# A change to a kernel

A Trainium2 kernel in Tile. Each change is traced through the code before it is run; then its result is given, and at the end why.

## The inputs

From the reference program:

~~~python
D_MODEL = 1024
BATCH = 1
SEQ = 512
DEPTH = 1
CHUNK = 64
Q_BLOCK = 128
N_META = 16
SB_HEADS = 8
SB_HEAD_DIM = 64
GLA_HEADS = 4
GLA_HEAD_DK = 128
GLA_HEAD_DV = 256
GATE_RANK = 16
GATE_TAU = 16.0
D_FF = 2816
CONV_W = 3
N_BRANCHES = 2
EPS = 1e-6
SB_WIDTH = SB_HEADS * SB_HEAD_DIM
GLA_K_WIDTH = GLA_HEADS * GLA_HEAD_DK
GLA_V_WIDTH = GLA_HEADS * GLA_HEAD_DV
IN_WIDTHS = (SB_WIDTH, SB_WIDTH, SB_WIDTH, GLA_K_WIDTH, GLA_K_WIDTH, GLA_V_WIDTH, GLA_V_WIDTH, GATE_RANK, N_BRANCHES * D_MODEL)
IN_TOTAL = 3 * SB_WIDTH + 2 * GLA_K_WIDTH + 2 * GLA_V_WIDTH + GATE_RANK + N_BRANCHES * D_MODEL
kernel_name = "hybrid_stickbreak_gla_convffn_block"
_drawn_inputs = setup_inputs
def setup_inputs(seed: int = 0) -> dict:
    key = jax.random.key(seed)
    ks = jax.random.split(key, 20)
    f32 = jnp.float32
    def nrm(k, shape, scale):
        return jax.random.normal(k, shape, f32) * scale
    def gain(k, n):
        return 1.0 + 0.02 * jax.random.normal(k, (DEPTH, n), f32)
    return {
        "x": nrm(ks[0], (BATCH, SEQ, D_MODEL), 1.0),
        "meta_tokens": nrm(ks[1], (N_META, D_MODEL), 1.0),
        "norm_mix_pre": gain(ks[2], D_MODEL),
        "w_in": nrm(ks[3], (DEPTH, D_MODEL, IN_TOTAL), D_MODEL ** -0.5),
        "w_gk_up": nrm(ks[4], (DEPTH, GATE_RANK, GLA_K_WIDTH), GATE_RANK ** -0.5),
        "b_gk": nrm(ks[5], (DEPTH, GLA_K_WIDTH), 0.1),
        "gla_head_norm": gain(ks[6], GLA_HEAD_DV),
        "w_sb_out": nrm(ks[7], (DEPTH, SB_WIDTH, D_MODEL), SB_WIDTH ** -0.5),
        "w_gla_out": nrm(ks[8], (DEPTH, GLA_V_WIDTH, D_MODEL), GLA_V_WIDTH ** -0.5),
        "w_o": nrm(ks[9], (DEPTH, D_MODEL, D_MODEL), D_MODEL ** -0.5),
        "norm_mix_post": gain(ks[10], D_MODEL),
        "norm_ffn_pre": gain(ks[11], D_MODEL),
        "w_ffn_up": nrm(ks[12], (DEPTH, D_MODEL, D_FF), D_MODEL ** -0.5),
        "w_ffn_gate": nrm(ks[13], (DEPTH, D_MODEL, D_FF), D_MODEL ** -0.5),
        "conv_w": nrm(ks[14], (DEPTH, CONV_W, D_FF), CONV_W ** -0.5),
        "conv_b": nrm(ks[15], (DEPTH, D_FF), 0.02),
        "w_ffn_down": nrm(ks[16], (DEPTH, D_FF, D_MODEL), D_FF ** -0.5),
        "norm_ffn_post": gain(ks[17], D_MODEL),
    }
def setup_inputs(seed=0):
    import zlib
    import numpy as np
    out = dict(_drawn_inputs(seed))
    spreads = {}
    factors = {'gla_head_norm': 4.892,
     'norm_mix_post': 3.547,
     'norm_ffn_pre': 3.407,
     'conv_b': 4.79,
     'norm_ffn_post': 4.973}
    for name, (base, spread) in spreads.items():
        noise = np.random.default_rng([zlib.crc32(name.encode()), seed]).standard_normal(out[name].shape)
        drawn = base * np.exp(spread * noise) if base else spread * noise
        out[name] = __import__('jax').numpy.asarray(drawn.astype(out[name].dtype))
    for name, factor in factors.items():
        out[name] = (out[name] * factor).astype(out[name].dtype)
    return out
~~~

## The kernel

This version passes the check below. Parts that the changes do not touch are left out, as marked.

~~~python
import math
from contextlib import ExitStack
import concourse.bass as bass
import concourse.tile as tile
from concourse import mybir
from concourse.masks import make_identity
from concourse._compat import with_exitstack
F32 = mybir.dt.float32
F32R = mybir.dt.float32r
I32 = mybir.dt.int32
AF = mybir.ActivationFunctionType
ALU = mybir.AluOpType
PSUM = bass.MemoryType.PSUM
P = 128
D = 1024
KT = D // P
NM = 16
SEQ = 512
T = NM + SEQ
SPLIT = 272
T0 = 14
TQ = T - T0
ALL = ((0, SPLIT), (SPLIT, T))
LATE = ((T0, SPLIT), (SPLIT, T))
OUTS = ((0, SPLIT - T0), (SPLIT - T0, TQ))
FFNS = ((0, 256), (256, TQ))
SBH, SBD = 8, 64
GH, GK, GV = 4, 128, 256
RANK = 16
FF = 2816
FT = FF // P
EPS = 1e-6
SET_LN_EXP = 6
C_SBQ, C_SBK, C_SBV = 0, 512, 1024
C_GQ, C_GK, C_GV, C_GR, C_LR = 1536, 2048, 2560, 3584, 4608
C_MSB, C_MGLA = 4624, 5648
WIDTHS = (KT, GV // P, KT, KT, (NM - T0) * KT, 4 * FT)
CHUNKS = [(0, 128), (128, 128), (256, 128), (384, 128), (512, 16)]
WARM = 6
GA = 3
CUT = (8, 16)
EARLY = 3
WIDE, LEVELS = (64, 32), (16, 8, 4, 2, 1)
@with_exitstack
def block_kernel(ctx: ExitStack, tc: tile.TileContext, by_feature, x, meta_tokens, norm_mix_pre, w_in, w_gk_up, b_gk,
                 gla_head_norm, w_sb_out, w_gla_out, w_o, norm_mix_post, norm_ffn_pre, w_ffn_up,
                 w_ffn_gate, conv_w, conv_b, w_ffn_down, norm_ffn_post, out):
    nc = tc.nc
    pe, act, dve, pool, sp = nc.tensor, nc.scalar, nc.vector, nc.gpsimd, nc.sync
    x = x[0]
    out = out[0]
    w_in, w_gk_up, w_sb_out, w_gla_out, w_o = w_in[0], w_gk_up[0], w_sb_out[0], w_gla_out[0], w_o[0]
    w_up, w_gate, w_down = w_ffn_up[0], w_ffn_gate[0], w_ffn_down[0]
    conv_w = conv_w[0]
    psm = ctx.enter_context(tc.tile_pool(name="psm", bufs=2, space=PSUM))
    pss = ctx.enter_context(tc.tile_pool(name="pss", bufs=2, space=PSUM))
    cst = ctx.enter_context(tc.tile_pool(name="cst", bufs=1))
    wp = ctx.enter_context(tc.tile_pool(name="wp", bufs=3))
    def mmt(name):
        return psm.tile([P, 1024], F32, tag="mm", name=name)
    def pst(name, tag="s"):
        return pss.tile([P, 512], F32, tag=tag, name=name)
    def f32(ap):
        return ap.bitcast(F32)
    last_raw = [None]
    def load_w(src, nk, name, hi_out=None, lo_out=None, lo_eng=pool, into=None):
        ncol = src.shape[-1]
        raw = wp.tile([P, nk, ncol], F32, tag="raw", name=f"raw_{name}")
        sp.dma_start(raw, src)
        last_raw[0] = raw
        if hi_out is None:
            hi_out = (into or wp).tile([P, nk, ncol], F32R, tag="wh", name=f"wh_{name}", bufs=2)
            lo_out = (into or wp).tile([P, nk, ncol], F32R, tag="wl", name=f"wl_{name}", bufs=2)
        act.copy(hi_out, raw)
        lo_eng.tensor_tensor(out=lo_out, in0=raw, in1=f32(hi_out), op=ALU.subtract)
        return hi_out, lo_out
    def cols(w, c0, n=P):
        return w[:, c0 : c0 + n].rearrange("(k p) m -> p k m", p=P)
    def wrows(w, k0, nk, c0, c1):
        return w[k0 * P : (k0 + nk) * P, c0:c1].rearrange("(k p) m -> p k m", p=P)
    def proj(w, xh, xl, segs, name, apart=False):
        wh, wl = w
        nk, m = wh.shape[1], wh.shape[2]
        (l0, l1), (_, l2) = segs
        pt = mmt(f"pt_{name}")
        segs = [(pt[:m, 512 - l1 + l0 : 512], l0, l1), (pt[:m, 512 : 512 + l2 - l1], l1, l2)]
        steps = [(k, a, b) for k in range(nk) for a, b in ((wh, xh), (wh, xl), (wl, xh))]
        for grp in ([[s] for s in segs] if apart else [segs]):
            for n, (k, a, b) in enumerate(steps):
                for dst, lo, hi in grp:
                    pe.matmul(dst, a[:, k, :], b[:, k, lo:hi], start=n == 0, stop=n == len(steps) - 1)
        return pt[:m, 512 - l1 + l0 : 512 + l2 - l1]
    last_exp = [None]
    def rstd_of(pl, ss, n, name, between=None):
        shp = list(ss.shape)
        r0 = pl.tile(shp, F32, tag=f"rs_r{shp[1]}", name=f"r0_{name}")
        act.activation(r0, ss, AF.Ln, scale=1.0 / n, bias=epst[: shp[0]])
        last_exp[0] = act.activation(r0, r0, AF.Exp, scale=-0.5)
        v = pl.tile(shp, F32, tag=f"rs_v{shp[1]}", name=f"v_{name}")
        dve.tensor_scalar(out=v, in0=ss, scalar1=-0.5 / n, scalar2=-0.5 * EPS, op0=ALU.mult, op1=ALU.add)
        if between:
            between()
        a = pl.tile(shp, F32, tag=f"rs_a{shp[1]}", name=f"a_{name}")
        if shp[1] == 1:
            dve.tensor_scalar(out=a, in0=v, scalar1=r0, scalar2=r0, op0=ALU.mult, op1=ALU.mult)
        else:
            dve.tensor_tensor(out=a, in0=r0, in1=r0, op=ALU.mult)
            dve.tensor_tensor(out=a, in0=a, in1=v, op=ALU.mult)
        dve.scalar_tensor_tensor(out=a, in0=a, scalar=1.5, in1=r0, op0=ALU.add, op1=ALU.mult)
        return a
    last_low = [None]
    def split(hi, lo, src):
        act.copy(hi, src)
        last_low[0] = dve.tensor_tensor(out=lo, in0=src, in1=f32(hi), op=ALU.subtract)
    def split_v(hi, lo, src):
        dve.tensor_copy(hi, src)
        dve.tensor_tensor(out=lo, in0=src, in1=f32(hi), op=ALU.subtract)
    def tables(n):
        return act.add_instruction(mybir.InstLoadActFuncSet(
            act_func_set_id=n, name=nc.get_next_instruction_name(), engine=mybir.EngineType.Activation, ins=[], outs=[]))
    def sigmoid(pl, x, m, nm, bufs=1, tag="lse", out=None):
        e = pl.tile(list(x.shape), F32, tag=tag, name=f"lse{nm}", bufs=bufs)
        act.activation(e, x, AF.Abs)
        if m is not None:
            dve.tensor_scalar(out=m, in0=x, scalar1=0.0, scalar2=None, op0=ALU.min)
        act.activation(e, e, AF.Exp, scale=-1.0)
        act.activation(e, e, AF.Ln, bias=1.0)
        if m is not None:
            dve.tensor_tensor(out=e, in0=m, in1=e, op=ALU.subtract)
        else:
            dve.scalar_tensor_tensor(out=e, in0=x, scalar=0.0, in1=e, op0=ALU.min, op1=ALU.subtract)
        out = e if out is None else out
        act.activation(out, e, AF.Exp)
        return out
    epst = cst.tile([P, 1], F32, name="epst")
    dve.memset(epst, EPS)
    tables(SET_LN_EXP)
    ident = cst.tile([P, P], F32, name="ident")
    make_identity(nc, ident)
    tri = cst.tile([P, P], F32R, name="tri")
    neg1 = cst.tile([P, P], F32R, name="neg1")
    ucum = cst.tile([P, P], F32, name="ucum")
    bf = cst.tile([P, sum(WIDTHS)], F32, name="bf")
    gT, ghT, g1T, g2T, mT, cw = (bf[:, sum(WIDTHS[:i]) : sum(WIDTHS[: i + 1])] for i in range(len(WIDTHS)))
    mT = mT.rearrange("p (t k) -> p t k", k=KT)
    cw = cw.rearrange("p (r m) -> p r m", m=FT)
    p1 = ExitStack()
    ph = p1.enter_context(tc.tile_pool(name="ph", bufs=1))
    hnh = ph.tile([P, KT, T], F32R, name="hnh")
    hnl = ph.tile([P, KT, T], F32R, name="hnl")
    last_yg = [None]
    last_hi = [None]
    def split_g(pl, hi, lo, src, g, nm, lo_eng=dve):
        y = pl.tile([P, *src.shape[1:]], F32, tag="yg", name=f"yg{nm}", bufs=4)
        last_yg[0] = dve.tensor_tensor(out=y, in0=src, in1=g.unsqueeze(2).broadcast_to(list(src.shape)), op=ALU.mult)
        last_hi[0] = act.copy(hi, y)
        return lo_eng.tensor_tensor(out=lo, in0=y, in1=f32(hi), op=ALU.subtract)
    def diagonal(pl, r, n, nm):
        d = pl.tile([P, P], F32, tag="dr", name=f"dr{nm}", bufs=2)
        dve.tensor_scalar(out=d[:n, :n], in0=ident[:n, :n], scalar1=r, scalar2=None, op0=ALU.mult)
        return d[:n, :n]
    with tc.tile_pool(name="p0", bufs=2, side="right") as p0:
        xts = {i: p0.tile([P, D], F32, name=f"xt{i}", bufs=1) for i in range(1, 5)}
        gbc = p0.tile([P, D], F32, name="gbc", bufs=1)
        xm = p0.tile([P, P], F32, name="xm", bufs=1)
        sp.dma_start(xts[1], x[0:P, :])
        sp.dma_start(gbc, norm_mix_pre[0].partition_broadcast(P))
        sp.dma_start(xts[2], x[P : 2 * P, :])
        sp.dma_start(xm, meta_tokens.rearrange("t (k p) -> (t k) p", p=P))
        sp.dma_start(bf, by_feature)
        def warm(n, nm):
            tp = pst(f"warm{nm}", "z")
            for _ in range(n):
                pe.matmul(tp[:, :P], ident, ident, start=True, stop=True)
        warm(10, 0)
        same = p0.tile([P, P], F32, name="same", bufs=1)
        pool.memset(same, 1.0)
        sv = same.rearrange("p (t k) -> p t k", k=KT)
        pool.affine_select(out=sv, in_=sv, compare_op=ALU.is_ge, fill=0.0, base=0, pattern=[[-KT, NM], [0, KT]], channel_multiplier=1)
        sel = pool.affine_select(out=sv, in_=sv, compare_op=ALU.is_ge, fill=0.0, base=KT - 1, pattern=[[KT, NM], [0, KT]], channel_multiplier=-1)
        def stats(i, after=None):
            xt = xts.get(i, xm)
            junk = p0.tile([P, D], F32, tag="junk", name=f"junk{i}", bufs=1)
            ss = p0.tile([P, 1], F32, tag="ss", name=f"ss{i}")
            with tc.issue_after(after.ins) if after else ExitStack():
                act.activation(junk[:, : xt.shape[1]], xt, AF.Square, accum_out=ss)
            if not i:
                tp = pst("ssm")
                pe.matmul(tp[:, :1], same, ss, start=True, stop=True)
                ss = tp[:, :1]
            return diagonal(p0, rstd_of(p0, ss, D, f"in{i}"), P, f"in{i}")
        def turned(i, dr):
            if not i:
                tp = pst("tpm")
                last_tp[0] = pe.matmul(tp[:, :P], xm, dr, start=True, stop=True)
                split_g(p0, hnh[:, :, :NM], hnl[:, :, :NM], tp[:, :P].rearrange("p (t k) -> p k t", k=KT), gT, "m")
                return
            t = slice(NM + (i - 1) * P, NM + i * P)
            for b in range(2):
                tp = pst(f"tp{i}_{b}", "sz"[i % 2])
                for k in range(4):
                    c = (4 * b + k) * P
                    last_tp[0] = pe.matmul(tp[:, k * P : (k + 1) * P], xgs[i][:, c : c + P], dr, start=True, stop=True)
                ks = slice(4 * b, 4 * b + 4)
                tp = tp.rearrange("p (k t) -> p k t", k=4)
                last_hi[0] = act.copy(hnh[:, ks, t], tp)
                last_yg[0] = dve.tensor_tensor(out=hnl[:, ks, t], in0=tp, in1=f32(hnh[:, ks, t]), op=ALU.subtract)
        xgs = {}
        def gained_x(i):
            xgs[i] = p0.tile([P, D], F32, tag="xg", name=f"xg{i}")
            return dve.tensor_tensor(out=xgs[i], in0=xts[i], in1=gbc, op=ALU.mult)
        last_tp = [None]
        gained_x(1)
        d1 = stats(1)
        gained_x(2)
        d2 = stats(2, last_exp[0])
        turned(1, d1)
        d0 = stats(0, last_exp[0])
        turned(2, d2)
        with tc.issue_after(last_exp[0].ins):
            first = {"k": load_w(cols(w_in, C_GK), KT, "gk0", lo_eng=dve)}
        for i in (3, 4):
            sp.dma_start(xts[i], x[(i - 1) * P : i * P, :])
        turned(0, d0)
        with tc.issue_after(last_tp[0].ins):
            warm(WARM, 1)
        first_half = last_hi[0], last_yg[0]
        with tc.issue_after(first_half[0].ins), tc.issue_after(first_half[1].ins):
            first["q"] = load_w(cols(w_in, C_GQ), KT, "gq0", lo_eng=dve)
            gained_x(3)
            d3 = stats(3)
            gained_x(4)
            d4 = stats(4)
        turned(3, d3)
        turned(4, d4)
    p2 = ExitStack()
    po_ = p2.enter_context(tc.tile_pool(name="po_", bufs=1, side="right"))
    oh = po_.tile([P, 8, TQ], F32R, name="oh")
    ol = po_.tile([P, 8, TQ], F32R, name="ol")
    pst_ = p2.enter_context(tc.tile_pool(name="stg", bufs=1, side="right"))
    def sb_proj(j):
        r = []
        for nm, c0 in (("k", C_SBK), ("q", C_SBQ), ("v", C_SBV)):
            t = pst_.tile([P, T], F32, tag=nm, name=f"raw_{nm}{j}")
            act.copy(t, proj(load_w(cols(w_in, c0 + j * P), KT, f"s{nm}{j}"), hnh, hnl, ALL, f"s{nm}{j}"))
            r.append(t)
        return r
    with ExitStack() as pgs:
        pgc = pgs.enter_context(tc.tile_pool(name="pgc", bufs=1))
        G = pgc.tile([P, 5, 512], F32, name="G")
        with tc.tile_pool(name="plr", bufs=2) as plr:
            wst = plr.tile([P, KT, 48], F32R, name="wst", bufs=1)
            pool.memset(f32(wst), 0.0)
            rlr = plr.tile([P, KT, RANK], F32, name="rlr", bufs=1)
            sp.dma_start(rlr, cols(w_in, C_LR, RANK))
            with tc.issue_after(last_exp[0].ins):
                act.copy(wst[:, :, 0:RANK], rlr)
            with ExitStack():
                wst_lo = pool.tensor_tensor(out=wst[:, :, 32 : 32 + RANK], in0=rlr, in1=f32(wst[:, :, 0:RANK]), op=ALU.subtract)
            wg = plr.tile([P, 512], F32R, name="wg", bufs=1)
            pool.memset(f32(wg), 0.0)
            rwg = plr.tile([RANK, 512], F32, name="rwg", bufs=1)
            sp.dma_start(rwg, w_gk_up)
            with tc.issue_after(last_yg[0].ins):
                for q in (0, 32, 96):
                    dve.tensor_copy(wg[q : q + RANK, :], rwg)
                dve.tensor_tensor(out=wg[64 : 64 + RANK, :], in0=rwg, in1=f32(wg[0:RANK, :]), op=ALU.subtract)
            bbc = plr.tile([P, 512], F32, name="bbc", bufs=1)
            sp.dma_start(bbc, b_gk[0].partition_broadcast(P))
            gst = plr.tile([P, T], F32R, name="gst", bufs=1)
            pool.memset(f32(gst), 0.0)
            for lo, hi in ALL:
                lr = pst(f"lr{lo}", "z")[:, : hi - lo]
                for k in range(KT):
                    for b, xx in enumerate((hnh, hnl)):
                        pe.matmul(lr[:48], wst[:, k, :], xx[:, k, lo:hi], start=k == 0 and b == 0, stop=k == KT - 1 and b == 1)
                act.copy(gst[0:RANK, lo:hi], lr[0:RANK])
                act.copy(gst[64 : 64 + RANK, lo:hi], lr[0:RANK])
                act.copy(gst[96 : 96 + RANK, lo:hi], lr[32 : 32 + RANK])
                dve.tensor_tensor(out=gst[32 : 32 + RANK, lo:hi], in0=lr[0:RANK], in1=f32(gst[0:RANK, lo:hi]), op=ALU.subtract)
            for c, (t, n) in enumerate(CHUNKS):
                pc = pst(f"pg{c}", "sz"[c % 2])
                pe.matmul(pc[:n], gst[:, t : t + n], wg, start=True, stop=True)
                X = plr.tile([P, 512], F32, tag="X", name=f"X{c}", bufs=5)
                dve.tensor_tensor(out=X[:n], in0=pc[:n], in1=bbc[:n], op=ALU.add)
                e = plr.tile([P, 512], F32, tag="e", name=f"e{c}", bufs=5)
                act.activation(e[:n], X[:n], AF.Abs)
                act.activation(e[:n], e[:n], AF.Exp, scale=-1.0)
                act.activation(e[:n], e[:n], AF.Ln, bias=1.0)
                dve.scalar_tensor_tensor(out=G[:n, c, :], in0=X[:n], scalar=0.0, in1=e[:n], op0=ALU.min, op1=ALU.subtract)
        mk = {}
        mkd = pgc.tile([P, T], F32, name="mkd")
        for h in LEVELS:
            with tc.issue_after(wst_lo.ins):
                m = pgc.tile([P, 264], F32, name=f"mk{h}")
# ... lines 296 to 301 left out
                if h <= 8:
# ... lines 303 to 305 left out
                    pool.affine_select(out=vt, in_=vt, compare_op=ALU.is_ge, fill=0.0, base=h - 1,
                                       pattern=[[2 * h, 8 // h], [0, h]], channel_multiplier=-1)
                with tc.issue_after(last_yg[0].ins):
                    dve.tensor_copy(m[:, 64:256].rearrange("p (c t) -> p c t", c=3), m[:, :64].unsqueeze(1).broadcast_to([P, 3, 64]))
                mk[h] = m
        with tc.issue_after(wst_lo.ins):
            pool.memset(mkd, 1.0)
            pool.affine_select(out=mkd[:, 512:], in_=mkd[:, 512:], compare_op=ALU.is_equal, fill=0.0, base=0,
                               pattern=[[-1, 16]], channel_multiplier=1)
        with tc.issue_after(last_yg[0].ins):
            dve.tensor_copy(mkd[:, :512].rearrange("p (c t) -> p c t", c=4), ident.unsqueeze(1).broadcast_to([P, 4, P]))
        with tc.issue_after(wst_lo.ins):
            tmpc = pgc.tile([P, P], F32, name="tmpc")
# ... lines 319 to 324 left out
        def gla_proj(h):
            r = []
            for nm, c0, sc in (("k", C_GK + h * P, 1.0), ("q", C_GQ + h * P, GK ** -0.5)):
                w = first[nm] if h == 0 else load_w(cols(w_in, c0), KT, f"g{nm}{h}")
                pt = proj(w, hnh, hnl, ALL, f"g{nm}{h}", apart=h == 0)
                t = pgc.tile([P, T], F32, tag=f"g{nm}", name=f"g{nm}{h}", bufs=2)
                act.mul(t, pt, sc)
                r.append(t)
            vT = pgc.tile([P, 2, T], F32, tag="gv", name=f"gv{h}", bufs=2)
            for u in range(2):
                pt = proj(load_w(cols(w_in, C_GV + (2 * h + u) * P), KT, f"gv{h}_{u}", lo_eng=pool if h or u else dve), hnh, hnl, ALL, f"gv{h}_{u}")
                act.copy(vT[:, u, :], pt)
            return (*r, vT)
        pg = pgs.enter_context(tc.tile_pool(name="pg", bufs=1))
        kts = [pg.tile([P, T], F32, name=f"kt{i}") for i in range(2)]
        for kt in kts:
            pool.memset(kt, 0.0)
        def gla(h, k, q, vT):
            pt = mmt(f"cum{h}")
            for c, (t, n) in enumerate(CHUNKS):
                pe.matmul(pt[:, t : t + n], G[:n, c, h * P : (h + 1) * P], ucum[:n, :n], start=True, stop=True)
            cum = pg.tile([P, T], F32, tag="cum", name=f"cum{h}", bufs=1)
            act.copy(cum, pt[:, :T])
            attT = pg.tile([P, T], F32, tag="attT", name=f"attT{h}", bufs=1)
            pool.memset(attT, 0.0)
            pt = mmt(f"dg{h}")
            for c, (t, n) in enumerate(CHUNKS):
                pe.matmul(pt[:n, t : t + n], k[:, t : t + n], q[:, t : t + n], start=True, stop=True)
            for rows, c in ((P, slice(0, 512)), (16, slice(512, T))):
                dve.copy_predicated(attT[:rows, c], mkd[:rows, c].bitcast(I32), pt[:rows, c])
            def factors(lv, n, kt):
                nb = n // (2 * lv)
                cv = cum[:, :n].rearrange("p (b l) -> p b l", l=2 * lv)
                Dt = pg.tile([P, T], F32, tag="D", name=f"D{h}_{lv}", bufs=2)
# ... lines 359 to 362 left out
                qt = pg.tile([P, 264], F32, tag="qt", name=f"qt{h}_{lv}", bufs=2)
# ... lines 364 to 395 left out
            ah = pg.tile([P, T], F32R, tag="ah", name=f"ah{h}", bufs=1)
            al = pg.tile([P, T], F32R, tag="al", name=f"al{h}", bufs=1)
            split(ah, al, attT)
            vh = pg.tile([P, 5, GV], F32R, tag="vh", name=f"vh{h}", bufs=1)
            vl = pg.tile([P, 5, GV], F32R, tag="vl", name=f"vl{h}", bufs=1)
            for c0, ncs in ((0, 2), (2, 2), (4, 1)):
                tp = pst(f"vt{h}_{c0}")
                n = CHUNKS[c0][1]
                for c in range(ncs):
                    t = CHUNKS[c0 + c][0]
                    for u in range(2):
                        pe.transpose(tp[:n, (2 * c + u) * P : (2 * c + u + 1) * P], vT[:, u, t : t + n], ident)
                tv = tp[:n, : ncs * GV].rearrange("p (c v) -> p c v", c=ncs)
                split(vh[:n, c0 : c0 + ncs, :], vl[:n, c0 : c0 + ncs, :], tv)
            eq = pg.tile([P, T], F32, tag="D", name=f"eq{h}", bufs=2)
            act.activation(eq[:, P:], cum[:, P:], AF.Exp)
            dve.tensor_tensor(out=eq[:, P:], in0=eq[:, P:], in1=q[:, P:], op=ALU.mult)
            qh = pg.tile([P, T - P], F32R, tag="qh", name=f"qh{h}", bufs=1)
            ql = pg.tile([P, T - P], F32R, tag="ql", name=f"ql{h}", bufs=1)
            split(qh, ql, eq[:, P:])
            el = pg.tile([P, 4], F32, tag="el", name=f"el{h}", bufs=2)
            cc = cum[:, :512].rearrange("p (c t) -> p c t", c=4)
            act.activation(el.unsqueeze(2), cc[:, :, P - 1 : P], AF.Exp)
            kd = pg.tile([P, T], F32, tag="D", name=f"kd{h}", bufs=2)
# ... lines 420 to 424 left out
            for c in range(4):
                pe.transpose(tp[:, c * P : (c + 1) * P], kd[:, c * P : (c + 1) * P], ident)
            kh = pg.tile([P, 512], F32R, tag="kh", name=f"kh{h}", bufs=1)
            kl = pg.tile([P, 512], F32R, tag="kl", name=f"kl{h}", bufs=1)
            split(kh, kl, tp)
            ob = pg.tile([P, 5, GV], F32, tag="ob", name=f"ob{h}", bufs=1)
            ss = pg.tile([P, 5], F32, tag="ss", name=f"gss{h}", bufs=2)
            dve.memset(ss, 1.0)
            junk = pg.tile([P, GV], F32, tag="gj", name=f"gj{h}", bufs=1)
            S = None
            for c, (t, n) in enumerate(CHUNKS):
# ... lines 436 to 444 left out
                if c < 4:
# ... lines 446 to 449 left out
                    Sn = pg.tile([P, GV], F32, tag="S", name=f"S{h}_{c}", bufs=2)
# ... lines 451 to 454 left out
                    S = Sn
                    Sh = pg.tile([P, GV], F32R, tag="Sh", name=f"Sh{h}_{c}", bufs=2)
                    Sl = pg.tile([P, GV], F32R, tag="Sl", name=f"Sl{h}_{c}", bufs=2)
                    split_v(Sh, Sl, S)
            r = rstd_of(pg, ss, GV, f"o{h}")
            sr = pg.tile([P, 2, TQ], F32, tag="sr", name=f"sr{h}", bufs=2)
            for u in (2 * h, 2 * h + 1):
                pt = proj(load_w(cols(w_in, C_GR + u * P), KT, f"gr{u}"), hnh, hnl, LATE, f"gr{u}")
                v = sr[:, u - 2 * h, :]
                act.copy(v, pt)
                e = sigmoid(pg, v, None, f"r{u}")
                dve.scalar_tensor_tensor(out=v, in0=v, scalar=ghT[:, u - 2 * h : u - 2 * h + 1], in1=e, op0=ALU.mult, op1=ALU.mult)
            for c0, ncs in ((0, 2), (2, 2), (4, 1)):
# ... lines 468 to 474 left out
                lo = max(t, T0)
                d = (slice(None), slice(2 * h, 2 * h + 2), slice(lo - T0, e - T0))
                g = pg.tile([P, 2, 256], F32, tag="gated", name=f"gated{h}_{c0}", bufs=1)[:, :, : e - lo]
                dve.tensor_tensor(out=g, in0=tp.rearrange("p (u t) -> p u t", u=2)[:, :, lo - t : e - t], in1=sr[:, :, lo - T0 : e - T0], op=ALU.mult)
# ... lines 479 to 483 left out
    pm = p1.enter_context(tc.tile_pool(name="pm", bufs=1))
    sbh = pm.tile([P, 4, T], F32R, name="sbh")
    sbl = pm.tile([P, 4, T], F32R, name="sbl")
    tg = pm.tile([P, 8, TQ], F32, name="tg")
    with tc.tile_pool(name="pa", bufs=1) as pa:
        def sb_parts(j, k, q, v):
            ks = pa.tile([P, 2, T], F32R, tag="ks", name=f"ks{j}")
            qh = pa.tile([P, 2, T], F32R, tag="qh", name=f"qh{j}")
            ql = pa.tile([P, 2, T], F32R, tag="ql", name=f"ql{j}")
# ... lines 493 to 501 left out
            vs = pa.tile([P, 5, 2, P], F32R, tag="vs", name=f"vs{j}")
            for c0, ncs, rows in ((0, 4, P), (4, 1, 16)):
                tp = pst(f"svt{j}_{c0}")
                for c in range(ncs):
                    pe.transpose(tp[:rows, c * P : (c + 1) * P], v[:, (c0 + c) * P : (c0 + c) * P + rows], ident)
                tv = tp[:rows, : ncs * P].rearrange("p (c h d) -> p c h d", c=ncs, h=2)
                split(vs[:rows, c0 : c0 + ncs, :, 0:64], vs[:rows, c0 : c0 + ncs, :, 64:128], tv)
            return ks, qh, ql, vs
        def logits(dst, w, hd, ks, qs, st):
            for i in range(2):
                pe.matmul(dst, w[0][:, hd, ks], w[1 + i][:, hd, qs], start=st and i == 0, stop=False, skip_group_check=True)
        def softplus(z, n, rows, nm, i):
            e = pa.tile([P, 512], F32, tag="e", name=f"e{nm}", bufs=2)
            act.activation(e[:rows, :n], z, AF.Abs)
            act.activation(e[:rows, :n], e[:rows, :n], AF.Exp, scale=-1.0)
            act.activation(e[:rows, :n], e[:rows, :n], AF.Ln, bias=1.0)
            v = pa.tile([P, 512], F32, tag="v", name=f"v{nm}", bufs=2)
            dve.scalar_tensor_tensor(out=v[:rows, :n], in0=z, scalar=0.0, in1=e[:rows, :n], op0=ALU.max, op1=ALU.add)
            return v
        def strict(ap, base, pattern):
            pool.affine_select(out=ap, in_=ap, compare_op=ALU.is_ge, fill=0.0, base=base, pattern=pattern, channel_multiplier=-1)
        def parts(src, tag, nm, rows, n, shape, bufs=1):
            hi = pa.tile(shape, F32R, tag=tag + "h", name=f"{tag}h{nm}", bufs=bufs)
            lo = pa.tile(shape, F32R, tag=tag + "l", name=f"{tag}l{nm}", bufs=bufs)
            split_v(hi[:rows, :n], lo[:rows, :n], src)
            return hi, lo
        def two(dst, lhs, hl, c1):
            for i in range(2):
                pe.matmul(dst, lhs, hl[i][c1], start=False, stop=False, skip_group_check=True)
        def weights(z, rows, n, nm, masks, tag, bufs, later=()):
            w = pa.tile([P, 512], F32, tag="w", name=f"w{nm}", bufs=2)
            act.activation(w[:rows, :n], z, AF.Exp)
            masks(w)
            for c, f in later:
                dve.tensor_tensor(out=w[:rows, c], in0=w[:rows, c], in1=f, op=ALU.mult)
            return parts(w[:rows, :n], tag, nm, rows, n, [P, n], bufs)
        def passed(nm, vp, rows, n, cs, tag):
            s = pst(f"s{nm}")[:, :n]
            for i in range(2):
                pe.matmul(s, neg1[:rows, :], vp[i][:rows, cs], start=i == 0, stop=i == 1)
            e = pa.tile([P, n], F32, tag=f"E{tag}", name=f"E{nm}")
            act.activation(e, s, AF.Exp)
            return e
        def sb(j, ks, qh, ql, vs):
            qk = (ks, qh, ql)
            S = slice
            o32 = pa.tile([P, T], F32, tag="o32", name=f"o32_{j}")
# ... lines 549 to 567 left out
            def mask3(w):
                w = w[:, :288].rearrange("p (h t) -> p h t", h=2)
                strict(w[:, :, :P], -1, [[0, 2], [1, P]])
                dve.tensor_tensor(out=w[:, :, P:], in0=w[:, :, P:], in1=e4, op=ALU.mult)
# ... lines 572 to 578 left out
            def add_halves(hd, src, t0, n):
                lo = pa.tile([64, 512], F32, tag="lo", name=f"lo{j}_{hd}_{t0}")
                act.copy(lo[:, :n], src[64:128])
                dve.tensor_tensor(out=o32[64 * hd : 64 * hd + 64, t0 : t0 + n], in0=src[0:64], in1=lo[:, :n], op=ALU.add)
            for hd in range(2):
                add_halves(hd, pm16[:, 16 * hd : 16 * hd + 16], 0, 16)
            for hd in range(2):
# ... lines 586 to 604 left out
                po = pst(f"po{j}_{hd}")
                first = True
                for i, t, wt in reversed(wts):
                    for b in wt:
                        pe.matmul(po[:, t - NM :], vs[:, i, hd, :], b, start=first, stop=False, skip_group_check=True)
                        first = False
                for b in w3:
                    pe.matmul(po[:, 384 - NM :], vs[:, 3, hd, :], b[:, 144 * hd : 144 * hd + 144], start=False, stop=False, skip_group_check=True)
# ... lines 613 to 616 left out
        def gated_gla(j):
            pt = proj(load_w(cols(w_in, C_MGLA + j * P), KT, f"mg{j}"), hnh, hnl, LATE, f"mg{j}")
            e = sigmoid(pa, pt, tg[:, j, :], f"g{j}")
            pt = proj(load_w(cols(w_gla_out, j * P), 8, f"go{j}"), oh, ol, OUTS, f"go{j}")
            dve.tensor_tensor(out=tg[:, j, :], in0=pt, in1=e, op=ALU.mult)
        for j in range(4):
# ... lines 623 to 630 left out
        pe_ = p2.enter_context(tc.tile_pool(name="pe_", bufs=1, side="right"))
        gates, mh, ml = {}, {}, {}
        def gate_sb(j):
            gates[j] = pe_.tile([P, TQ], F32, tag=f"mh{j}", name=f"gate{j}")
            m = pe_.tile([P, TQ], F32, tag=f"ml{j}", name=f"min{j}")
            pt = proj(load_w(cols(w_in, C_MSB + j * P), KT, f"ms{j}"), hnh, hnl, LATE, f"ms{j}")
            sigmoid(pe_, pt, m, f"s{j}", 2, out=gates[j])
        for j in range(8):
            gate_sb(j)
    pr = p2.enter_context(tc.tile_pool(name="pr", bufs=1, side="right"))
    woh = pr.tile([P, 8, 512], F32R, name="woh")
    wol = pr.tile([P, 8, 512], F32R, name="wol")
    m2 = pr.tile([P, 8, NM - T0], F32, name="m2")
    acc = pr.tile([P, NM - T0, D], F32, name="acc")
    def accumulate(k0, c):
        for kk in range(2):
            for t in range(NM - T0):
                w, m = last_raw[0][:, kk, :], m2[:, k0 + kk, t : t + 1]
                if k0 + kk:
                    dve.scalar_tensor_tensor(out=acc[:, t, c], in0=w, scalar=m, in1=acc[:, t, c], op0=ALU.mult, op1=ALU.add)
                else:
                    dve.tensor_scalar(out=acc[:, t, c], in0=w, scalar1=m, scalar2=None, op0=ALU.mult)
    for j in range(8):
        e = pr.tile([P, TQ], F32, tag="e", name=f"mix{j}", bufs=2)
        pt = proj(load_w(cols(w_sb_out, j * P), 4, f"so{j}"), sbh, sbl, LATE, f"so{j}")
        dve.tensor_tensor(out=e, in0=pt, in1=gates[j], op=ALU.mult)
        dve.tensor_tensor(out=e, in0=e, in1=tg[:, j, :], op=ALU.add)
        mh[j] = pe_.tile([P, TQ], F32R, tag=f"mh{j}", name=f"mh{j}")
        ml[j] = pe_.tile([P, TQ], F32R, tag=f"ml{j}", name=f"ml{j}")
        split(mh[j], ml[j], e)
        dve.tensor_copy(m2[:, j, :], e[:, : NM - T0])
        if j % 2:
            load_w(wrows(w_o, j - 1, 2, 512, D), 2, f"o{j}", hi_out=woh[:, j - 1 : j + 1, :], lo_out=wol[:, j - 1 : j + 1, :])
            accumulate(j - 1, slice(512, D))
    p1.close()
    p3 = ExitStack()
    pf = p3.enter_context(tc.tile_pool(name="pf", bufs=1))
    hb = pf.tile([P, 4, D], F32, name="hb")
    dr = ctx.enter_context(tc.tile_pool(name="dr", bufs=1, space=bass.MemoryType.DRAM))
    hbd = dr.tile([4, P, D], F32, name="hbd")
    pn = p3.enter_context(tc.tile_pool(name="pn", bufs=1))
    h2h = pn.tile([P, KT, TQ], F32R, name="h2h")
    h2l = pn.tile([P, KT, TQ], F32R, name="h2l")
    wx = p3.enter_context(tc.tile_pool(name="wx", bufs=1))
    with tc.tile_pool(name="pw", bufs=1) as pw:
        g1bc = pw.tile([P, D], F32, name="g1bc")
        act.dma_start(g1bc, norm_mix_post[0].partition_broadcast(P))
        xr = pw.tile([P, 4, D], F32, name="xr")
        act.dma_start(xr, x.rearrange("(i p) d -> p i d", p=P))
        sq = pw.tile([P, 5, 2], F32, name="sq")
        sq2 = pw.tile([P, 5, 2], F32, name="sq2")
        def gained(i, pt, hf):
            c = slice(hf * 512, hf * 512 + 512)
            junk = pw.tile([P, 512], F32, tag="junk", name=f"wj{i}_{hf}")
            act.activation(junk, pt, AF.Square, accum_out=sq[:, i, hf : hf + 1])
            dve.tensor_tensor(out=hb[:, i - 1, c], in0=pt, in1=g1bc[:, c], op=ALU.mult)
        def whole(i, sq, nm):
            ss = pw.tile([P, 1], F32, tag="ss", name=f"{nm}{i}", bufs=2)
            dve.tensor_tensor(out=ss, in0=sq[:, i, 0:1], in1=sq[:, i, 1:2], op=ALU.add)
            return rstd_of(pw, ss, D, f"{nm}{i}")
        last_ht = {}
        def normed(i):
            t, h, xi = slice((i - 1) * P, i * P), hb[:, i - 1, :], xr[:, i - 1, :]
            r = whole(i, sq, "mix")
            for hf in range(2):
                c = slice(hf * 512, hf * 512 + 512)
                dve.scalar_tensor_tensor(out=h[:, c], in0=h[:, c], scalar=r, in1=xi[:, c], op0=ALU.mult, op1=ALU.add)
                junk = pw.tile([P, 512], F32, tag="junk", name=f"wk{i}_{hf}")
                act.activation(junk, h[:, c], AF.Square, accum_out=sq2[:, i, hf : hf + 1])
            dr = diagonal(pw, whole(i, sq2, "ffn"), P, f"ffn{i}")
            for b in range(2):
# ... lines 702 to 707 left out
        def mini():
# ... lines 709 to 714 left out
            def rstd(src, nm):
                s = pw.tile([P, KT, nt], F32, tag="msq", name=f"msq{nm}")
                act.activation(s, src, AF.Square)
                tp = pst(f"ms{nm}")
                yield
                pe.matmul(tp[:, : nt * KT], ones, s.rearrange("p k t -> p (k t)"), start=True, stop=True)
                ss = pw.tile([P, nt], F32, tag="mss", name=f"mss{nm}")
                dve.tensor_reduce(out=ss, in_=tp[:, : nt * KT].rearrange("p (k t) -> p t k", t=nt), op=ALU.add, axis=mybir.AxisListType.X)
                return rstd_of(pw, ss, D, nm).unsqueeze(1).broadcast_to([P, KT, nt])
            h = pw.tile([P, KT, nt], F32, name="hm")
# ... lines 725 to 727 left out
            g = pw.tile([P, KT, nt], F32, name="hmg")
# ... lines 729 to 732 left out
        ones = pw.tile([P, P], F32, name="ones")
        pool.memset(ones, 1.0)
        pos = [mmt("wo01"), mmt("wo23")]
        d0 = [pos[i // 2][:, (i % 2) * 512 : (i % 2) * 512 + 512] for i in range(4)]
        for k in range(8):
            if k % 2 == 0:
                wh, wl = load_w(wrows(w_o, k, 2, 0, 512), 2, f"oa{k}")
                accumulate(k, slice(0, 512))
            a, b = wh[:, k % 2, :], wl[:, k % 2, :]
            for i in range(4):
                t = slice(i * P + NM - T0, i * P + P + NM - T0)
                for q, (m, w) in enumerate(((mh, a), (mh, b), (ml, a))):
                    pe.matmul(d0[i], m[k][:, t], w, start=k == 0 and q == 0, stop=k == 7 and q == 2)
        last_mm = [None]
        def second(i):
            t = (i - 1) * P + NM - T0
            ops = [(m[k][:, t : t + P], w[:, k, :]) for k in range(8) for m, w in ((mh, woh), (mh, wol), (ml, woh))]
            pt = pst(f"wob{i}", "z")
            for q, (a, b) in enumerate(ops):
                after = sum(q >= c for c in CUT) if i == 4 else 0
                with tc.issue_after(last_ht[after].ins) if after else ExitStack():
                    last_mm[0] = pe.matmul(pt, a, b, start=q == 0, stop=q == len(ops) - 1)
            return pt
        gained(1, second(1), 1)
        for i in (1, 2, 3, 4):
            gained(i, d0[i - 1], 0)
        m = mini()
        for i in (2, 3, 4):
            pt = second(i)
            if i > 2:
                with tc.issue_after(last_mm[0].ins):
                    next(m)
            gained(i, pt, 1)
            normed(i - 1)
            if i == GA:
                late = last_exp[0]
        next(m)
        normed(4)
# ... lines 771 to 773 left out
    NP, HT = FT // 2, SEQ // 2
    pq = ctx.enter_context(tc.tile_pool(name="pq", bufs=1, side="right"))
    S2, A12, A22, S4, S3 = range(5)
    As = pq.tile([P, 5, NP, HT], F32, name="As")
    A11 = pq.tile([P, 2, NP, HT], F32R, tag="first", name="A11")
    S1 = pq.tile([P, 2, NP, HT], F32R, tag="second", name="S1")
    with tc.tile_pool(name="pu", bufs=2) as pu:
        for m in range(FT):
            pt = proj(load_w(cols(w_up, m * P), KT, f"up{m}", into=wx if m % 2 else None), h2h, h2l, FFNS, f"up{m}", apart=m < 2)
            if m % 2 == 0:
                yp = pu.tile([P, 3, HT], F32, tag="yp", name=f"yp{m}", bufs=1)
                y = yp[:, 0:2, :].rearrange("p s t -> p (s t)")
                dst = y
            else:
                y = pu.tile([P, SEQ], F32, tag="y", name=f"cy{m}", bufs=1)
# ... lines 789 to 794 left out
            last_gelu = act.activation(y, y, AF.Gelu_apprx_tanh)
            with tc.issue_after(late.ins) if m < 2 else ExitStack():
                wh, wl = load_w(cols(w_gate, m * P), KT, f"ga{m}", into=wx if m % 2 else None)
            pg_ = pst(f"ga{m}", "z")
            for lo, hi in ((0, 256), (256, 512)) if m < 2 else ((0, 512),):
# ... lines 800 to 813 left out
            dve.tensor_tensor(out=As[:, S4, p, :], in0=As[:, S2, p, :], in1=As[:, A12, p, :], op=ALU.add)
    with tc.issue_after(last_gelu.ins):
        tables(SET_LN_EXP)
    p3.close()
    with tc.tile_pool(name="pd", bufs=1, reuse_waits="tile") as pd:
        wd = w_down.rearrange("(q s p) m -> s p q m", s=2, p=P)
        HC = D // 2
        CH = [(q, min(2, NP - q)) for q in range(0, NP, 2)]
        p1 = pd.tile([P, 2, HC], F32, name="p1")
        yb = pd.tile([P, 4, D], F32, name="yb")
        g3bc = pd.tile([P, D], F32, name="g3bc")
        junk = pd.tile([P, HC], F32, name="dj")
        ssq = pd.tile([P, 4, 2], F32, name="ssq")
        tw = pd.tile([P, NP, HC], F32, name="tw")
        L, R = slice(0, HC), slice(HC, D)
        def block(s, c, q, nk):
            return wd[s][:, q : q + nk, c]
        def raw_of(s, c, q, nk, nm):
            r = wp.tile([P, nk, HC], F32, tag="raw", name=f"raw_{nm}{q}")
            last_raw[0] = sp.dma_start(r, block(s, c, q, nk))
            return r
        turn = [0]
        def product(nm, operand, source, dsts, first, last, beside=None, apart=False):
            ops, mm = [], [None, None]
            for n, (q, nk) in enumerate(CH):
                src = source(q, nk)
                pl_ = pd if turn[0] % 4 > 1 else wp
                turn[0] += 1
                wh = pl_.tile([P, nk, HC], F32R, tag="wh", name=f"wh_{nm}{q}", bufs=2)
                wl = pl_.tile([P, nk, HC], F32R, tag="wl", name=f"wl_{nm}{q}", bufs=2)
# ... lines 844 to 853 left out
                for i, k, j, a, b in ops:
                    with tc.issue_after(mm[0].ins) if apart and i and n == len(CH) - 1 else ExitStack():
                        mm[i] = pe.matmul(dsts[i], a, b, start=first and k == 0 and j == 0, stop=last and k == NP - 1 and j == 2, skip_group_check=True)
                ops = []
        def whole(o):
            return lambda q, nk, nm: (o[:, 0, q : q + nk, :], o[:, 1, q : q + nk, :])
        def late_split(o):
            def of(q, nk, nm):
                sh = pd.tile([P, nk, HT], F32R, tag="sh", name=f"sh_{nm}{q}", bufs=2)
                sl = pd.tile([P, nk, HT], F32R, tag="sl", name=f"sl_{nm}{q}", bufs=2)
                split(sh, sl, As[:, o, q : q + nk, :])
                return sh, sl
            return of
        def plain(s, c, nm):
            return lambda q, nk: raw_of(s, c, q, nk, nm)
        def add(c, nm, q, nk):
            r = c(q, nk)
            t = tw[:, q : q + nk, :]
            dve.tensor_tensor(out=t, in0=t, in1=r, op=ALU.add)
            return t
        def kept(t):
            return lambda q, nk: t[:, q : q + nk, :]
        def by_transfer(t, s, c):
            return lambda n, q, nk: pool.dma_start(out=t[:, q : q + nk, :], in_=block(s, c, q, nk), accum_op=ALU.add)
        def halves(t):
            return [t[:, i * HC : i * HC + HC] for i in range(2)]
        def square(i, src, h):
            act.activation(junk, src, AF.Square, accum_out=ssq[:, i, h : h + 1])
        def gain(i, src, c):
            dve.tensor_tensor(out=yb[:, i, c], in0=src, in1=g3bc[:, c], op=ALU.mult)
        def finish(i, c, src):
            s1 = pd.tile([P, 1], F32, tag="s1", name=f"s1_{i}", bufs=2)
            dve.tensor_reduce(out=s1, in_=ssq[:, i, :], op=ALU.add, axis=mybir.AxisListType.X)
            r = rstd_of(pd, s1, D, f"out{i}", lambda: gain(i, src, c))
            for hf in range(2):
                c = slice(hf * HC, hf * HC + HC)
                dve.scalar_tensor_tensor(out=yb[:, i, c], in0=yb[:, i, c], scalar=r, in1=hbr[:, i, c], op0=ALU.mult, op1=ALU.add)
                (sp if hf else act).dma_start(out[i * P : (i + 1) * P, c], yb[:, i, c])
        first = {q: raw_of(0, L, q, nk, "p1") for q, nk in CH[:EARLY]}
        act.dma_start(g3bc, norm_ffn_post[0].partition_broadcast(P))
        for q, nk in [c for pair in zip(CH[EARLY:], CH[:EARLY]) for c in pair]:
            sp.dma_start(tw[:, q : q + nk, :], block(0, L, q, nk))
        def later(*jobs):
            def of(n, q, nk):
                for job in jobs:
                    job(n, q, nk)
            return of
        def t1(n, q, nk):
            add(plain(0, R, "t1"), "t1", q, nk)
        def t2(shift):
            def of(n, q, nk):
                if 0 <= n + shift < len(CH):
                    add(kept(tv), "t2", *CH[n + shift])
            return of
        def t4(odd):
            def of(n, q, nk):
                if n % 2 == odd:
                    r = raw_of(1, L, q, nk, "t4")
                    with tc.issue_after(last_low[0].ins):
                        add(lambda q, nk: r, "t4", q, nk)
            return of
        qa = [pst("dA0"), pst("dA1", "z")]
        product("p1", whole(A11), lambda q, nk: first.get(q, tw[:, q : q + nk, :]), qa, True, True, t1)
        tv = pq.tile([P, NP, HC], F32, tag="first", name="tv")
        for q, nk in CH:
            sp.dma_start(tv[:, q : q + nk, :], block(1, R, q, nk))
        for i in range(2):
            act.copy(p1[:, i, :], qa[i])
        qd = halves(mmt("dD"))
        product("p5", whole(S1), kept(tw), qd, True, True, t2(-3))
        for i in range(2):
            act.copy(yb[:, 2 + i, R], qd[i])
        qb = halves(mmt("dB"))
        product("p6", late_split(S2), kept(tw), qb, True, True, t2(3))
        for i in range(2):
            dve.tensor_tensor(out=yb[:, i, R], in0=qb[i], in1=p1[:, i, :], op=ALU.add)
        product("p3", late_split(S4), kept(tv), qd, False, True, later(by_transfer(tv, 0, R), t4(0)))
        hbr = pq.tile([P, 2 * NP * HT], F32, tag="second", name="hbr")[:, : 4 * D].rearrange("p (i d) -> p i d", d=D)
# ... lines 932 to 936 left out
        for i in range(2):
# ... lines 938 to 941 left out
            gain(2 + i, o[:, R], R)
        with tc.issue_after(last_raw[0].ins):
            for i in (2, 3, 0, 1):
                sp.dma_start(hbr[:, i, :], hbd[i])
        qe = [pst("dE0"), pst("dE1", "z")]
        product("p4", late_split(A22), kept(tw), qe, True, True)
# ... lines 948 to 956 left out
_INS = ["x", "meta_tokens", "norm_mix_pre", "w_in", "w_gk_up", "b_gk", "gla_head_norm", "w_sb_out", "w_gla_out", "w_o",
        "norm_mix_post", "norm_ffn_pre", "w_ffn_up", "w_ffn_gate", "conv_w", "conv_b", "w_ffn_down", "norm_ffn_post"]
_OUTS = [((1, SEQ, D), "float32")]
def kernel(**inputs):
# ... lines 961 to 967 left out
    f = {n: _np.asarray(inputs[n]) for n in _INS}
    parts = [f["norm_mix_pre"][0], f["gla_head_norm"][0], f["norm_mix_post"][0], f["norm_ffn_pre"][0], f["meta_tokens"][T0:],
             f["conv_w"][0], f["conv_b"][0]]
    f["by_feature"] = _np.concatenate([col(a) for a in parts], axis=1)
    for name in ["by_feature"] + _INS:
        a = _np.ascontiguousarray(f[name])
        arrays[f"in_{name}_dram"] = a
        args.append(nc.dram_tensor(f"in_{name}_dram", a.shape, mybir.dt.from_np(a.dtype), kind="ExternalInput").ap())
    for i, (shape, dtype) in enumerate(_OUTS):
        args.append(nc.dram_tensor(f"out_{i}_dram", shape, mybir.dt.from_np(_np.dtype(dtype)), kind="ExternalOutput").ap())
    with _tile.TileContext(nc, schedule_with_timeline_sim=True) as tc:
        block_kernel(tc, *args)
    r = _run(nc, [arrays], core_ids=[0])
    return r.results[0]["out_0_dram"]
~~~

## The check

Each version is built for the chip and then run in the instruction-level simulator with its race detector on. The run must end, and the outputs must be finite and agree with the reference within bounds. A version can fail by a data race, a semaphore race, a deadlock, NaN or inf, wrong values, a read of memory that it has not written, or a refusal by the build. The simulator fills memory that was never written with NaN and refuses most reads of bytes that still belong to an earlier tile. Tile gives a tile its slot at its first write; tiles of one tag take their slots in the order in which the code first writes them, while other ready work may be reordered; a deadlock over slots is found when the kernel is built.

## Change 1, to the kernel above

~~~diff
--- before.py
+++ after.py
@@ -155,24 +155,29 @@
         last_yg[0] = dve.tensor_tensor(out=y, in0=src, in1=g.unsqueeze(2).broadcast_to(list(src.shape)), op=ALU.mult)
         last_hi[0] = act.copy(hi, y)
         return lo_eng.tensor_tensor(out=lo, in0=y, in1=f32(hi), op=ALU.subtract)
+    last_dr = [None]
     def diagonal(pl, r, n, nm):
         d = pl.tile([P, P], F32, tag="dr", name=f"dr{nm}", bufs=2)
-        dve.tensor_scalar(out=d[:n, :n], in0=ident[:n, :n], scalar1=r, scalar2=None, op0=ALU.mult)
+        last_dr[0] = dve.tensor_scalar(out=d[:n, :n], in0=ident[:n, :n], scalar1=r, scalar2=None, op0=ALU.mult)
         return d[:n, :n]
     with tc.tile_pool(name="p0", bufs=2, side="right") as p0:
         xts = {i: p0.tile([P, D], F32, name=f"xt{i}", bufs=1) for i in range(1, 5)}
-        gbc = p0.tile([P, D], F32, name="gbc", bufs=1)
         xm = p0.tile([P, P], F32, name="xm", bufs=1)
-        sp.dma_start(xts[1], x[0:P, :])
-        sp.dma_start(gbc, norm_mix_pre[0].partition_broadcast(P))
-        sp.dma_start(xts[2], x[P : 2 * P, :])
+        g1 = p0.tile([1, D], F32, name="g1", bufs=1)
         sp.dma_start(xm, meta_tokens.rearrange("t (k p) -> (t k) p", p=P))
-        sp.dma_start(bf, by_feature)
+        sp.dma_start(g1, norm_mix_pre)
+        for i in (1, 2):
+            sp.dma_start(xts[i], x[(i - 1) * P : i * P, :])
         def warm(n, nm):
             tp = pst(f"warm{nm}", "z")
             for _ in range(n):
                 pe.matmul(tp[:, :P], ident, ident, start=True, stop=True)
-        warm(10, 0)
+        warm(6, 0)
+        one1 = p0.tile([1, P], F32, name="one1", bufs=1)
+        dve.memset(one1, 1.0)
+        gbc = mmt("gbc")
+        for hf in range(2):
+            pe.matmul(gbc[:, hf * 512 : hf * 512 + 512], one1, g1[:, hf * 512 : hf * 512 + 512], start=True, stop=True)
         same = p0.tile([P, P], F32, name="same", bufs=1)
         pool.memset(same, 1.0)
         sv = same.rearrange("p (t k) -> p t k", k=KT)
@@ -210,18 +215,19 @@
             xgs[i] = p0.tile([P, D], F32, tag="xg", name=f"xg{i}")
             return dve.tensor_tensor(out=xgs[i], in0=xts[i], in1=gbc, op=ALU.mult)
         last_tp = [None]
+        turned(0, stats(0))
         gained_x(1)
         d1 = stats(1)
-        gained_x(2)
+        with tc.issue_after(last_dr[0].ins):
+            gained_x(2)
         d2 = stats(2, last_exp[0])
         turned(1, d1)
-        d0 = stats(0, last_exp[0])
+        with tc.issue_after(last_exp[0].ins), tc.issue_after(last_dr[0].ins):
+            first = {"k": load_w(cols(w_in, C_GK), KT, "gk0", lo_eng=dve)}
         turned(2, d2)
-        with tc.issue_after(last_exp[0].ins):
-            first = {"k": load_w(cols(w_in, C_GK), KT, "gk0", lo_eng=dve)}
+        sp.dma_start(bf, by_feature)
         for i in (3, 4):
             sp.dma_start(xts[i], x[(i - 1) * P : i * P, :])
-        turned(0, d0)
         with tc.issue_after(last_tp[0].ins):
             warm(WARM, 1)
         first_half = last_hi[0], last_yg[0]
~~~

### Trace

1. The diff, hunk by hunk.
- Hunk 1a: adds `last_dr`, which holds the last VectorE `tensor_scalar` of `diagonal`. Tag `dr` (2 slots) is unchanged.
- Hunk 1b: removes the SBUF tile `gbc` and its broadcast DMA. Adds `g1` [1, 1024] in `p0`, loaded from `norm_mix_pre`. The sync queue order becomes `xm`, `g1`, `xt1`, `xt2`. The load of `bf` leaves this place.
- Hunk 1c: `warm(10, 0)` becomes `warm(6, 0)`. Adds `one1` [1, 128], set to 1.0. `gbc` becomes `mmt("gbc")`, a PSUM tile [128, 1024] fp32 of tag `mm` (2 slots of 2 banks), written by two matmuls.
- Hunk 2a: `turned(0, stats(0))` moves to the front. It touches `xm`, `same`, tag `s` of `pss`, `gT`, `hnh[:, :, :16]` and `hnl[:, :, :16]`.
- Hunk 2b: `gained_x(2)` and the load `gk0` are placed behind `last_dr[0]`, and `gk0` now comes before `turned(2, d2)`.
- Hunk 2c: `sp.dma_start(bf, by_feature)` now stands after `turned(2, d2)`. The later `turned(0, d0)` is removed.

2. The moved read of `gT`. Who writes those bytes before the first read?
`gT` is a view: `gT, ghT, ... = (bf[:, sum(WIDTHS[:i]) : sum(WIDTHS[: i + 1])] ...)`. With `WIDTHS[0] = KT = 8` it is `bf[:, 0:8]`.
`turned(0, ...)` takes the branch `if not i:` and calls `split_g(p0, hnh[:, :, :NM], hnl[:, :, :NM], ..., gT, "m")`. Its first instruction is `dve.tensor_tensor(out=y, in0=src, in1=g.unsqueeze(2).broadcast_to(...), op=ALU.mult)` with `g = gT`.
`bf` is created as `cst.tile([P, sum(WIDTHS)], F32, name="bf")` with no memset. The only printed writer is `sp.dma_start(bf, by_feature)`.
In the passing code this DMA is the fifth load of the `p0` block, traced before every `turned` call. In the new code the traced order is `turned(0, stats(0))`, `gained_x(1)`, `stats(1)`, `gained_x(2)`, `stats(2)`, `turned(1)`, `load_w(gk0)`, `turned(2)`, and only then the DMA into `bf`.
All code between the creation of `bf` and `turned(0, ...)` is printed, so no omitted line can write it. The read of `bf[:, 0:8]` is therefore traced before the first write of the tile.

3. Can the schedule put the DMA first in any case? Dependencies follow the traced order of accesses. A read traced before a write gives no read-after-write edge. It gives a write-after-read edge, so the DMA waits for the VectorE multiply and cannot land earlier.
The multiply then reads columns 0 to 7 of `bf` on all 128 partitions, 32 bytes each, before any instruction has written them under that name. Had the value flowed on, it would enter `yg`, then `hnh[:, :, 0:16]` and `hnl[:, :, 0:16]`, and every `proj` over `ALL`, which starts at column 0.
A tile gets its slot at its first write, and here a read precedes that write. The Trainium skill does not say how the builder treats that case, so a stop during the build cannot be excluded. What the printed lines show is a read of unwritten memory, on every schedule.

4. The new PSUM `gbc`: are the operands legal? `one1` is [1, 128] as the stationary operand (K = 1, M = 128), and `g1[:, 0:512]` and `g1[:, 512:1024]` are [1, 512] moving operands. Both start at partition 0 and both are fp32.
The outputs are `gbc[:, 0:512]` and `gbc[:, 512:1024]`, each 512 fp32 values, 2 KiB, one bank. Each has `start=True, stop=True`, so each overwrites its own bank, and together they cover all 1024 columns.
`norm_mix_pre` has shape (1, 1024), which matches `g1`. The memset of `one1` and the DMA into `g1` are both traced before the matmuls. The product is 1.0 times the gain, the same values as the old broadcast up to fp32 matmul rounding.

5. The reader of `gbc`. `gained_x` runs `dve.tensor_tensor(out=xgs[i], in0=xts[i], in1=gbc, op=ALU.mult)`. The Trainium skill, in "PSUM — Partial Sum Buffer", allows a VectorE instruction at most one tensor input from PSUM; `xts[i]` is SBUF, so only `gbc` counts. The read spans two banks, which "Advanced Engine Details and Errata" permits for one instruction on trn2. Only VectorE reads the tile, after both matmuls that write it.

6. Slots of tag `mm`: does holding `gbc` deadlock? The tag has 2 slots. `gbc` takes one and keeps it until `gained_x(4)`. The projections that follow call `mmt` through `proj`; the first takes the free slot, and the second needs the slot of `gbc` or the release of the first.
`gained_x(3)` and `gained_x(4)` need `xts[3]`, `xts[4]`, a free `xg` slot and the order behind `first_half`. The `xg` slots are freed by the matmuls of `turned(1)` and `turned(2)`, which use `pss`. None of these waits on an `mm` tile, so the slot is released without a cycle. PSUM stays at 4 banks for `mm` and 2 each for `s` and `z`, 8 in all. The call of `gla_proj` is among the left-out lines.

7. Slots of tag `dr`, 2 in number. The order of writes is now `d0`, `d1`, `d2`, `d3`, `d4`. `d0` is consumed by the matmul in `turned(0)` before `d2` needs its slot. `d3` needs the slot of `d1`, freed by `turned(1)`, and `d4` that of `d2`, freed by `turned(2)`. Every release is traced before the allocation that needs it.

8. The new `issue_after` edges. `last_dr[0]` at `gained_x(2)` is the diagonal of `stats(1)`, traced earlier, and it does not depend on `xg2`. At `gk0` it is the diagonal of `stats(2)`, and `last_exp[0]` is the Exp of `stats(2)`; neither depends on the weight load. `last_dr[0]` is set by `stats(0)` before any use, so `.ins` exists. Both edges point backwards and close no loop.

9. The remaining places. `first_half` and `last_tp[0]` now come from `turned(2, d2)` instead of `turned(0, d0)`; they steer order only. `same` is written before `stats(0)` reads it, since its memset and selects are traced above the definitions. `warm(6, 0)` writes a `z` tile that nothing reads. The other views of `bf` (`ghT`, `g1T`, `g2T`, `mT`, `cw`) have no printed use before the moved DMA. SBUF growth is small: `g1` replaces `gbc` at the same 4 KiB per partition, and `one1` adds 512 bytes.

10. Weighing. Steps 4 to 9 close. One fault remains, from steps 2 and 3: `split_g` in `turned(0, stats(0))` reads `gT` from `bf` before `sp.dma_start(bf, by_feature)`, and the DMA is ordered behind that read. It is certain on every schedule and comes early, before any projection. NaN in `hnh` would only be its consequence. The forecast is a failure by a read of memory that was never written, with a refusal at build time or a NaN report as the less likely forms.

Verdict before the run: it reads memory that it has not written, or goes out of bounds (chance of passing: 3 in 100).

### Result

The version read memory that it had not written, or went out of bounds.

~~~text
RuntimeError: Attempt to read data for sbuf tensor bf_78 (id: 11) accessed memory that's uninitialized
~~~

## Trying a fix

Steps 2 and 3 found it: `bf_78` is the tile `bf`, whose view `gT` is read by `split_g` in `turned(0, stats(0))` ahead of the moved load. The load must be traced before that read; only this placement is at fault.

~~~diff
--- before.py
+++ after.py
@@ -169,4 +169,5 @@
         for i in (1, 2):
             sp.dma_start(xts[i], x[(i - 1) * P : i * P, :])
+        sp.dma_start(bf, by_feature)
         def warm(n, nm):
             tp = pst(f"warm{nm}", "z")
@@ -226,5 +227,4 @@
             first = {"k": load_w(cols(w_in, C_GK), KT, "gk0", lo_eng=dve)}
         turned(2, d2)
-        sp.dma_start(bf, by_feature)
         for i in (3, 4):
             sp.dma_start(xts[i], x[(i - 1) * P : i * P, :])
~~~

The load of all 130 columns of `bf` is now traced before `turned(0, stats(0))`, so the multiply that reads `gT` waits for it. The patch adds no tile and no byte. What remains is the PSUM tile `gbc`, which holds one of the two `mm` slots until `gained_x(4)`, and the new order edges. All of them point backwards, so a pass is likely. Chance of passing: 88 in 100.

The patched version passed the check.

The run confirms the cure: `bf` is loaded before the multiply that reads `gT`, with the rest of change 1 in place; the patched version was not run on a chip. The patch gives up the late place of that load, which now stands behind `xt1` and `xt2` on the sync queue and ahead of the loads of `gk0`, `xt3` and `xt4`.

## Why change 1 failed

Tile takes dependencies from the traced order, so a DMA traced after a read does not feed that read. Before the change the same multiply was protected because the DMA stood among the first loads of `p0`. A chip would be harmed too, by the code: nothing orders the load before the multiply, so stale SBUF bytes would scale the 16 meta-token columns of `hnh` and `hnl` (not run).

The trace in hindsight. The forecast was right, by the real cause. Steps 2 and 3 decided it, and they hold. The result settles the doubt of step 3: the build did not refuse the read before the first write, and the simulator stopped at the read rather than reporting NaN later. The write-after-read edge claimed there rested on general dependency tracking; the message fits it but does not show it. Step 6 rested in part on the left-out call of `gla_proj`; the patched version keeps `gbc` in PSUM and the new `issue_after` edges and passes, so the conclusions of steps 6 and 8, no deadlock and no loop, are borne out by the build and the run in the simulator.

To carry over. When a change moves a load later or a consumer earlier in a Tile kernel, list every view cut from the loaded tile (here `gT` from `bf`) and check that the load is still traced before the first read of each view, helpers included.
